# A change to a kernel

A Trainium2 kernel in raw Bass. Each change is traced through the code before it is run; then its result is given, and at the end why.

## The inputs

From the reference program:

~~~python
D_MODEL = 2048
BATCH = 1
SEQ = 512
DEPTH = 1
GRID_W = 64
CTX_LEN = 256
HEAD_DIM = 128
A_Q_HEADS = 6
A_KV_HEADS = 2
B_Q_HEADS = 6
B_KV_HEADS = 2
CONV_CH = D_MODEL - (A_Q_HEADS + B_Q_HEADS) * HEAD_DIM
CONV_WIDTH = 3
WINDOW = 128
Q_BLOCK = 128
ROPE_BASE = 10000.0
ROPE_PAIRS = HEAD_DIM // 4
NORM_EPS = 1e-6
NEG_INF = -1e30
ATTN_SCALE = HEAD_DIM ** -0.5
FFN_HIDDEN = ((8 * D_MODEL + 3 * 256 - 1) // (3 * 256)) * 256
KV_W_A = A_KV_HEADS * HEAD_DIM
KV_W_B = B_KV_HEADS * HEAD_DIM
OFF_AK = 0
OFF_AV = OFF_AK + KV_W_A
OFF_BK = OFF_AV + KV_W_A
OFF_BV = OFF_BK + KV_W_B
KV_COLS = OFF_BV + KV_W_B
OFF_AQ = KV_COLS
OFF_BQ = OFF_AQ + A_Q_HEADS * HEAD_DIM
OFF_CONV = OFF_BQ + B_Q_HEADS * HEAD_DIM
IN_COLS = OFF_CONV + 3 * CONV_CH
N_MOD = 6
kernel_name = "hybrid_parallel_groups_dit_block"
_drawn_inputs = setup_inputs
def setup_inputs(seed: int = 0) -> dict:
    key = jax.random.key(seed)
    ks = jax.random.split(key, 20)
    f32 = jnp.float32
    D, F, L = D_MODEL, FFN_HIDDEN, DEPTH
    def nrm(k, shape, scale):
        return jax.random.normal(k, shape, f32) * scale
    return {
        "x": nrm(ks[0], (BATCH, SEQ, D), 1.0),
        "c": nrm(ks[1], (BATCH, D), 1.0),
        "ctx": nrm(ks[2], (BATCH, CTX_LEN, D), 1.0),
        "c_ctx": nrm(ks[3], (D,), 1.0),
        "w_ada": nrm(ks[4], (L, D, N_MOD * D), D ** -0.5),
        "b_ada": nrm(ks[5], (L, N_MOD * D), 0.01),
        "g_mix_pre": 1.0 + nrm(ks[6], (L, D), 0.02),
        "g_mix_post": 1.0 + nrm(ks[7], (L, D), 0.02),
        "g_ffn_pre": 1.0 + nrm(ks[8], (L, D), 0.02),
        "g_ffn_post": 1.0 + nrm(ks[9], (L, D), 0.02),
        "w_in": nrm(ks[10], (L, D, IN_COLS), D ** -0.5),
        "q_norm": 1.0 + nrm(ks[11], (L, HEAD_DIM), 0.02),
        "k_norm": 1.0 + nrm(ks[12], (L, HEAD_DIM), 0.02),
        "sink": nrm(ks[13], (L, B_Q_HEADS), 1.0),
        "conv_w": nrm(ks[14], (L, CONV_WIDTH, CONV_CH), CONV_WIDTH ** -0.5),
        "w_out": nrm(ks[15], (L, D, D), D ** -0.5),
        "w_gate": nrm(ks[16], (L, D, F), D ** -0.5),
        "w_up": nrm(ks[17], (L, D, F), D ** -0.5),
        "w_down": nrm(ks[18], (L, F, D), F ** -0.5),
    }
def setup_inputs(seed=0):
    import zlib
    import numpy as np
    out = dict(_drawn_inputs(seed))
    spreads = {}
    factors = {'b_ada': 3.278,
     'g_mix_pre': 3.392,
     'g_mix_post': 4.75,
     'g_ffn_pre': 4.723,
     'g_ffn_post': 58.927,
     'q_norm': 35.022,
     'k_norm': 102.883,
     'sink': 8.0}
    for name, (base, spread) in spreads.items():
        noise = np.random.default_rng([zlib.crc32(name.encode()), seed]).standard_normal(out[name].shape)
        drawn = base * np.exp(spread * noise) if base else spread * noise
        out[name] = __import__('jax').numpy.asarray(drawn.astype(out[name].dtype))
    for name, factor in factors.items():
        out[name] = (out[name] * factor).astype(out[name].dtype)
    return out
~~~

## The kernel

This version passes the check below. Parts that the changes do not touch are left out, as marked.

~~~python
from contextlib import ExitStack
import concourse.bass as bass
from concourse import mybir
ALU = mybir.AluOpType
ACT = mybir.ActivationFunctionType
AX = mybir.AxisListType
F32 = mybir.dt.float32
F32R = mybir.dt.float32r
P = 128
D = 2048
KC = D // P
SEQ = 512
CTX = 256
TOK = SEQ + CTX
NQB = SEQ // P
HEADS = 12
A_HEADS = 6
GROUP = 3
FFN = 5632
# ... lines 20 to 22 left out
UCOLS = 256
UCH = 4
UNIT = UCH * UCOLS
RING = 4
ADA0_UNITS = 64
IN_JOBS = 16
OUT_JOBS = 8
GROUPS = FFN // (4 * P)
GROUP_UNITS = 24
U_IN = ADA0_UNITS
U_OUT = U_IN + 4 * IN_JOBS
U_FFN = U_OUT + 4 * OUT_JOBS
U_END = U_FFN + GROUPS * GROUP_UNITS
# ... lines 36 to 42 stand in the diff
R_QKV = R_C + 32768
R_STAGE = R_QKV + 49152
R_WHI = R_STAGE + 16384
R_WLO = R_WHI + 16384
# ... lines 47 to 50 left out
    return v % 2, ADA0_UNITS // 4 + v // 2 + 1
def ada_steps(u):
    if u < U_Q:
# ... lines 54 to 60 stand in the diff
    h, n = divmod(i, NQB)
    if h < A_HEADS:
        return 0, SEQ
    lo, hi = max(n - 1, 0), min(n + 2, NQB)
    return P * lo, P * (hi - lo)
def hybrid_block(nc, a, out):
    ctx = ExitStack()
    def sb(name, shape, at, dt=F32):
        return nc.alloc_sbuf_tensor_at(name, shape, dt, offset=at)
    def sem(name):
        return ctx.enter_context(nc.semaphore(name))
    with ctx:
        PS = ctx.enter_context(nc.psum_tensor("PS", [P, 8, 512], F32))
        psf = PS[:, :, :].rearrange("p b n -> p (b n)")
        xtok = sb("xtok", [P, 6, D], R_H)
        junk = sb("junk", [P, D], R_H + 49152)
        row4 = sb("row4", [4, 1024], R_H + 57344)
# ... lines 78 to 85 stand in the diff
        qsq = sb("qsq", [P, 2, SEQ], R_C + 4096)
        qsw = sb("qsw", [P, 2, SEQ], R_C + 8192)
        gpre = sb("gpre", [P, 4, SEQ], R_C)
        gpost = sb("gpost", [P, 4, SEQ], R_C + 8192)
# ... lines 90 to 103 stand in the diff
        stage = sb("stage", [P, RING, UNIT], R_STAGE)
        whi = sb("whi", [P, RING, UNIT], R_WHI, F32R)
        wlo = sb("wlo", [P, RING, UNIT], R_WLO, F32R)
        rows = sb("rows", [P, 2, P], R_ACC)
        acc = sb("acc", [P, 1024], R_ACC)
        sg = sb("sg", [P, 2, SEQ], R_ACC)
        at = [R_SMALL]
        def small(name, shape, dt=F32):
            n = 4
            for s in shape[1:]:
                n *= s
            t = sb(name, shape, at[0], dt)
            at[0] += (n + 31) // 32 * 32
            return t
        ident = small("ident", [P, P])
        ones = small("ones", [P, P])
# ... lines 120 to 126 left out
        sil = small("sil", [P, 32])
        silp = small("silp", [P, 64 + 124], F32R)
        msum = small("msum", [P, 32, 4])
        modc = small("modc", [P, 96])
        modx = small("modx", [P, 32])
# ... lines 132 to 137 stand in the diff
        rsum = small("rsum", [P, 48])
        rinv = small("rinv", [P, 48])
        esink = small("esink", [P, 48])
# ... lines 141 to 143 left out
        g_mix_pre, g_mix_post = colB[:, 0:16], colB[:, 16:32]
# ... lines 145 to 149 left out
        v_in = a["w_in"].rearrange("(k p) n -> p k n", p=P)
        v_out = a["w_out"].rearrange("(k p) n -> p k n", p=P)
        v_gate = a["w_gate"].rearrange("(k p) n -> p k n", p=P)
# ... lines 153 to 158 stand in the diff
        x2_in = sem("x2_in")
        stage_in = [sem(f"stage_in{s}") for s in range(RING)]
        ada_in = [sem(f"ada_in{s}") for s in range(2)]
# ... lines 162 to 167 left out
        lo_ready = sem("lo_ready")
        unit_used = sem("unit_used")
# ... lines 170 to 176 left out
        mods = sem("mods")
# ... lines 178 to 182 left out
        mod_add = sem("mod_add")
        bank_act = sem("bank_act")
        bank_dve = sem("bank_dve")
# ... lines 186 to 198 left out
        p_done = sem("p_done")
        es_done = sem("es_done")
        pn_done = sem("pn_done")
        pt_turned = sem("pt_turned")
        pt_lat = sem("pt_lat")
        pt_ctx = sem("pt_ctx")
# ... lines 205 to 218 stand in the diff
        gate_done = sem("gate_done")
        hid_done = sem("hid_done")
        hid_hi = sem("hid_hi")
        hid_lo = sem("hid_lo")
        facc_done = sem("facc_done")
# ... lines 224 to 234 stand in the diff
        def _(sp):
            def w_load(slot, src):
                sp.dma_start(stage[:, slot, :].rearrange("p (k n) -> p k n", k=UCH), src).then_inc(stage_in[slot], 16)
            for b in range(4):
                for k in range(KC):
                    u = 16 * b + k
                    if u >= RING:
                        sp.wait_ge(lo_ready, u - RING + 1)
                    sp.dma_start(stage[:, u % RING, :], v_ada[:, k, 1024 * b:1024 * b + 1024])\
                        .then_inc(stage_in[u % RING], 16)
            for q in range(2):
                sp.wait_ge(lo_ready, U_IN - 3 + q)
                w_load(q, v_in[:, 4 * q:4 * q + 4, 0:UCOLS])
            for q in (2, 3):
                sp.wait_ge(lo_ready, U_IN + q - 1)
                w_load(q % 2, v_in[:, 4 * q:4 * q + 4, 0:UCOLS])
            with sp.Fori(1, IN_JOBS) as j:
                for q in range(4):
                    sp.wait_ge(lo_ready, U_IN - 1 + q + 4 * j)
# ... lines 254 to 261 stand in the diff
                r = 0
                for pair in range(2):
                    for w in (v_gate, v_up):
                        for q in range(4):
                            sp.wait_ge(lo_ready, U_FFN - 3 + r + GROUP_UNITS * g)
                            w_load(r % RING, w[:, 4 * q:4 * q + 4, bass.ds(512 * g + UCOLS * pair, UCOLS)])
                            r += 1
                for d in range(8):
                    sp.wait_ge(lo_ready, U_FFN - 3 + r + GROUP_UNITS * g)
                    w_load(r % RING, v_down[:, bass.ds(4 * g, 4), UCOLS * d:UCOLS * d + UCOLS])
# ... lines 272 to 283 stand in the diff
            nc.gpsimd.memset(silp[:, :].bitcast(F32), 0.0).then_inc(setup, 1)
            pool.wait_ge(lo_ready, ADA0_UNITS)
            for k in range(KC):
# ... lines 287 to 289 left out
            with pool.Fori(1, 8) as b:
                for k in range(KC):
# ... lines 292 to 297 stand in the diff
                return nc.scalar.activation(dst, src, ACT.Copy)
            def split_hi(u, slot, count):
                act.wait_ge(stage_in[slot], 16 * count)
                act.wait_ge(unit_used, u - RING + 1)
                copy_(whi[:, u % RING, :], stage[:, slot, :]).then_inc(hi_ready, 1)
            def sqrt_(use, dst, src):
                act.wait_ge(rms, RSQRT_STEPS * use + 1)
                nc.scalar.activation(dst, src, ACT.Sqrt).then_inc(rms, 1)
            ld = lambda dst, src: act.dma_start(dst, src).then_inc(const_in, 16)
# ... lines 307 to 323 left out
            for t in range(6):
                src = a["x"][P * t:P * t + P, :] if t < 4 else a["ctx"][P * (t - 4):P * (t - 4) + P, :]
# ... lines 326 to 441 left out
            def exp_item(i):
# ... lines 443 to 451 left out
                nc.scalar.activation(prob[i % 3][:, 512 - w:TOK], psf[:, s0 + 512 - w:s0 + TOK], ACT.Exp,
                                     bias=nb[:, i:i + 1], scale=sc, accum_out=rsum[:, i:i + 1]).then_inc(p_done, 1)
                if h >= A_HEADS:
                    nc.scalar.activation(esink[:, i:i + 1], sinkc[:, h - A_HEADS:h - A_HEADS + 1], ACT.Exp,
                                         bias=nb[:, i:i + 1]).then_inc(es_done, 1)
# ... lines 457 to 464 left out
            def keep_o_hi(h):
                act.wait_ge(o_done, h + 1)
                copy_(hhi[:, h, :], PS[:, 6 + h % 2, :]).then_inc(o_hi, 1)
# ... lines 468 to 473 left out
                    keep_o_hi(i // 4 - 1)
            keep_o_hi(HEADS - 1)
# ... lines 476 to 487 stand in the diff
                    split_hi(u, *slot_in(u))
                else:
# ... lines 490 to 508 stand in the diff
                        act.wait_ge(unit_used, U_FFN + 1 + r + GROUP_UNITS * g)
                        act.wait_ge(hid_lo, 4 * g + 2 * half)
                        for s in range(2):
                            nc.scalar.activation(sg[:, s, :], PS[:, s, :], ACT.Silu).then_inc(gate_done, 1)
                    def upper(half):
                        for s in range(2):
                            act.wait_ge(hid_done, 4 * g + 2 * half + s + 1)
                            copy_(hidhi[:, 2 * half + s, :], sg[:, s, :]).then_inc(hid_hi, 1)
                    if r in (3, 11):
# ... lines 518 to 523 stand in the diff
                        copy_(whi[:, r % RING, :], stage[:, r % RING, :]).then_inc(hi_ready, 1)
# ... lines 525 to 543 stand in the diff
            def link(ins):
                own[0] += 1
                ins.then_inc(dchain, 1)
                dve.wait_ge(dchain, own[0])
            def split_lo(u, slot):
                dve.wait_ge(hi_ready, u + 1)
                nc.vector.tensor_tensor(wlo[:, u % RING, :], stage[:, slot, :], whi[:, u % RING, :].bitcast(F32),
                                        ALU.subtract).then_inc(lo_ready, 1)
            def rsqrt_head(use, dst, sums, n):
                nc.vector.tensor_scalar(dst, sums, 1.0 / n, EPS, ALU.mult, ALU.add).then_inc(rms, 1)
            def rsqrt_tail(use, mean, root, tmp):
                n = RSQRT_STEPS * use + 2
                steps = (
                    lambda: nc.vector.reciprocal(root, root),
                    lambda: nc.vector.tensor_tensor(tmp, root, root, ALU.mult),
                    lambda: nc.vector.tensor_tensor(tmp, tmp, mean, ALU.mult),
                    lambda: nc.vector.tensor_scalar(tmp, tmp, -0.5, 1.5, ALU.mult, ALU.add),
                    lambda: nc.vector.tensor_tensor(root, root, tmp, ALU.mult),
                )
                for step in steps:
                    dve.wait_ge(rms, n)
                    step().then_inc(rms, 1)
                    n += 1
                dve.wait_ge(rms, n)
# ... lines 568 to 623 left out
            def ada_step():
                n = seen[0]
# ... lines 626 to 632 stand in the diff
                    dve.wait_ge(ada_used, n)
                if k == 0:
                    nc.vector.tensor_scalar(acc[:], w, sil[:, k:k + 1], None, ALU.mult).then_inc(ada_used, 1)
# ... lines 636 to 638 left out
            def mod_block(b):
                dve.wait_ge(ada_sum, b + 1)
                nc.vector.tensor_tensor(modc[:, 32 + 8 * b:40 + 8 * b], PS[:, 6, 0:8],
                                        bA[:, 32 + 8 * b:40 + 8 * b], ALU.add).then_inc(mod_add, 1)
# ... lines 643 to 701 left out
            for u in range(U_IN + 4, U_OUT + 4):
# ... lines 703 to 735 left out
                    conv(1)
                if e == U_Q + 48:
# ... lines 738 to 743 stand in the diff
            for c in range(4):
                dve.wait_ge(o_hi, c + 1)
                dve.wait_ge(conv_y, c + 1)
                nc.vector.tensor_tensor(hlo[:, 12 + c, :], gpre[:, c, :], hhi[:, 12 + c, :].bitcast(F32),
                                        ALU.subtract).then_inc(o_lo, 1)
# ... lines 749 to 787 left out
            def keep_o_lo(h):
                dve.wait_ge(o_hi, 4 + h + 1)
                nc.vector.tensor_tensor(hlo[:, h, :], PS[:, 6 + h % 2, :], hhi[:, h, :].bitcast(F32), ALU.subtract)\
                    .then_inc(o_lo, 1)
            for i in range(4 * HEADS + LAG):
                if i < 4 * HEADS:
                    row_max(i)
                if 1 <= i <= 4 * HEADS:
                    normalise(i - 1)
                if i >= LAG:
                    keep_pt(i - LAG)
# ... lines 799 to 875 stand in the diff
                        half = r // 8
                        dve.wait_ge(unit_used, U_FFN + 1 + r + GROUP_UNITS * g)
                        for s in range(2):
                            dve.wait_ge(gate_done, 4 * g + 2 * half + s + 1)
                            nc.vector.tensor_tensor(sg[:, s, :], PS[:, 2 + s, :], sg[:, s, :], ALU.mult)\
                                .then_inc(hid_done, 1)
                        for s in range(2):
                            dve.wait_ge(hid_hi, 4 * g + 2 * half + s + 1)
                            nc.vector.tensor_tensor(hidlo[:, 2 * half + s, :], sg[:, s, :],
                                                    hidhi[:, 2 * half + s, :].bitcast(F32), ALU.subtract)\
                                .then_inc(hid_lo, 1)
                    if r >= 16:
                        d = r - 16
                        dve.wait_ge(unit_used, U_FFN + 1 + r + GROUP_UNITS * g)
                        for s in range(2):
                            y = facc[:, 2 * d + s, :]
                            nc.vector.tensor_tensor(y, PS[:, 2 * (d % 2) + s, :], y, ALU.add)\
# ... lines 893 to 898 stand in the diff
                                                whi[:, r % RING, :].bitcast(F32), ALU.subtract).then_inc(lo_ready, 1)
            with dve.Fori(0, GROUPS - 1) as g:
                ffn(g, False)
# ... lines 902 to 922 stand in the diff
            def three(dst, w, x, start, stop):
                (w_hi, w_lo), (x_hi, x_lo) = w, x
                mm(dst, w_hi, x_hi, start=start, stop=False)
                mm(dst, w_hi, x_lo, start=False, stop=False)
                return mm(dst, w_lo, x_hi, start=False, stop=stop)
# ... lines 928 to 934 left out
            def turn_rows(b):
                pe.wait_ge(row_kept, b + 1)
                for q in range(8):
                    n = 4 * (8 * b + q)
                    last = nc.tensor.transpose(PS[:, 6, n:n + 4], row4[:, P * q:P * q + P], ident[0:4, 0:4])
# ... lines 940 to 966 left out
            def ada_reduce(b):
                pe.wait_ge(ada_used, 16 * b + 16)
                pe.wait_ge(mod_add, b)
                for q in range(8):
                    last = mm(PS[:, 6, q:q + 1], acc[:, P * q:P * q + P], ones[:, 0:1], start=True, stop=True)
                last.then_inc(ada_sum, 1)
# ... lines 973 to 992 left out
            def v_units(b):
                for q in range(4):
                    u = U_IN + 8 * b + 4 + q
                    pe.wait_ge(lo_ready, u + 1)
                    for i in range(UCH):
# ... lines 998 to 1000 left out
                        for t in range(6):
# ... lines 1002 to 1005 left out
                            last = three(PS[:, 3 + t // 2, UCOLS * (t % 2):UCOLS * (t % 2) + UCOLS], x, w,
# ... lines 1007 to 1015 left out
            def banks_empty(n_act, n_dve):
                pe.wait_ge(bank_act, n_act)
                pe.wait_ge(bank_dve, n_dve)
# ... lines 1019 to 1023 left out
            v_units(1)
            banks_empty(8, 4)
            def product(banks, slot, q, first, last_, x=(hhi, hlo), chunk_ready=None):
# ... lines 1027 to 1033 stand in the diff
                return last
            def q_sum(j):
                pe.wait_ge(qsq_made, 2 * j + 2)
                for s in range(2):
                    for n in range(NQB):
                        c = NQB * (2 * j + s) + n
                        last = mm(PS[:, 7, c:c + 1], qsq[:, s, P * n:P * n + P], ones[:, 0:1], start=True, stop=True)
                last.then_inc(qsum, 1)
# ... lines 1042 to 1071 left out
            def turn(i):
# ... lines 1073 to 1080 left out
                for k in range(2):
                    last = nc.tensor.transpose(PS[:, 5, P * k:P * k + P], prob[i % 3][:, 512 + P * k:640 + P * k], ident[:])
                last.then_inc(pt_turned, 1)
            def values(h):
# ... lines 1085 to 1087 left out
                if h == 0:
                    pe.wait_ge(mod_add, 6)
                if h >= 2:
                    pe.wait_ge(o_lo, 4 + h - 1)
                o = PS[:, 6 + h % 2, :]
                mm(o, vv[:, 4, P * kv:P * kv + P], pt[:, h % 2, 4, :], start=True, stop=False)
                mm(o, vv[:, 5, P * kv:P * kv + P], pt[:, h % 2, 5, :], start=False, stop=False)
                for k in range(4):
                    q0, q1 = (0, SEQ) if h < A_HEADS else (P * max(k - 1, 0), P * min(k + 2, NQB))
# ... lines 1097 to 1176 stand in the diff
    inv = np.power(10000.0, -np.arange(pairs) / pairs).astype(np.float32)
    t = np.arange(SEQ)
    place = (t // grid_w, t % grid_w)
# ... lines 1180 to 1211 left out
~~~

## The check

Each version is built for the chip and then run in the instruction-level simulator with its race detector on. The run must end, and the outputs must be finite and agree with the reference within bounds. A version can fail by a data race, a semaphore race, a deadlock, NaN or inf, wrong values, a read of memory that it has not written, or a refusal by the build. The simulator fills memory that was never written with NaN and refuses most reads of bytes that still belong to an earlier tile. The race detector takes semaphore waits and drains, with what follows from them, as order. Queue order serves between TensorE's matmuls and transposes, except in the row-tile case below; on another engine it does not order a compute instruction's write after an earlier compute instruction's read, whatever the distance. It also counts as data races, when nothing orders them, two engines on one PSUM bank and 32-partition quadrant, reads included; two matmuls from different row tiles of one tiling mode into one bank and quadrant; and two Pool instructions in which different Q7 cores both read or both write the same 16 partitions, the cores being counted from each operand's start partition. A wait on an engine's compute instruction covers its earlier compute instructions. Most reads of SBUF or PSUM bytes last written under another tensor's name are refused, padding included.

## Change 1, to the kernel above

~~~diff
--- before.py
+++ after.py
@@ -36,7 +36,7 @@
 U_Q = U_IN + 16
 RSQRT_STEPS = 7
 LAG = 2
-H2_BUF = (6, 7, 1)
+OUT_ORDER = (3, 0, 1, 2)
 BASE = 16512
 R_H = BASE
 R_C = R_H + 65536
@@ -54,7 +54,9 @@
         return (3, 3, 2)[(u - U_IN - RING) % 3]
     if u < U_OUT:
         return (2, 1, 1, 1, 2, 1, 1, 1, 2, 1, 1, 2)[(u - U_Q) % 12]
-    return int(u < U_FFN)
+    if U_OUT + 5 <= u < U_OUT + 29:
+        return (2, 1, 1)[(u - U_OUT - 5) % 3]
+    return 0
 def ffn_fills(slot):
     return ADA0_UNITS // 4 + (2 * (IN_JOBS + OUT_JOBS) if slot < 2 else 0)
 def key_window(i):
@@ -78,8 +80,8 @@
         hhi = sb("hhi", [P, KC, SEQ], R_H, F32R)
         hlo = sb("hlo", [P, KC, SEQ], R_H + 32768, F32R)
         tsq = sb("tsq", [P, 2, SEQ], R_H)
-        tst = sb("tst", [P, 4, SEQ], R_H + 4096)
-        ostage = sb("ostage", [P, 2, NQB, 512], R_H + 16384)
+        fsum = sb("fsum", [P, SEQ], R_H + 4096)
+        otok = sb("otok", [P, NQB, D], R_H + 32768)
         chi = sb("chi", [P, KC, CTX], R_C, F32R)
         clo = sb("clo", [P, KC, CTX], R_C + 16384, F32R)
         qraw = sb("qraw", [P, 2, SEQ], R_C)
@@ -90,14 +92,16 @@
         zpad = sb("zpad", [P, 4, SEQ + 2], R_C + 16384)
         pt = sb("pt", [P, 2, 6, SEQ], R_C)
         prob = [sb(f"prob{n}", [P, TOK], R_C + 24576 + 3072 * n) for n in range(2)]
-        yT = sb("yT", [P, KC, SEQ], R_C)
+        ytok = sb("ytok", [P, NQB, D], R_C)
         xT = sb("xT", [P, KC, TOK], R_QKV)
         qT = sb("qT", [P, HEADS, SEQ], R_QKV)
         kT = sb("kT", [P, 4, TOK], R_QKV + 24576)
         vv = sb("vv", [P, 6, 512], R_QKV + 36864)
         ktmp = sb("ktmp", [P, 8, TOK], R_QKV)
         xtok2 = sb("xtok2", [P, NQB, D], R_QKV)
-        jst = sb("jst", [P, 8, SEQ], R_QKV + 32768)
+        grow = sb("grow", [P, D], R_QKV + 32768)
+        h2t = sb("h2t", [P, 3, SEQ], R_QKV + 32768)
+        diag = sb("diag", [P, KC, P], R_QKV + 40960)
         facc = sb("facc", [P, KC, SEQ], R_QKV)
         hidhi = sb("hidhi", [P, 4, SEQ], R_QKV + 32768, F32R)
         hidlo = sb("hidlo", [P, 4, SEQ], R_QKV + 40960, F32R)
@@ -132,6 +136,9 @@
         gain = small("gain", [P, 5, KC])
         xss = small("xss", [P, 4, 6])
         qss = small("qss", [P, 4, 24])
+        yss = small("yss", [P, NQB, OUT_JOBS])
+        tss = small("tss", [P, 3, 4, NQB])
+        ysq = small("ysq", [P, UCOLS])
         sinkc = small("sinkc", [P, A_HEADS])
         mx = small("mx", [P, 48])
         nb = small("nb", [P, 48])
@@ -153,6 +160,7 @@
         v_up = a["w_up"].rearrange("(k p) n -> p k n", p=P)
         v_down = a["w_down"].rearrange("(k p) n -> p k n", p=P)
         o_tok = out.rearrange("(t p) n -> p t n", p=P)
+        facc_tok = facc[:, :, :].rearrange("p (c t) n -> p c t n", c=4)
         const_in = sem("const_in")
         mask_in = sem("mask_in")
         x_in = [sem(f"x_in{t}") for t in range(6)]
@@ -205,14 +213,16 @@
         o_done = sem("o_done")
         o_hi = sem("o_hi")
         o_lo = sem("o_lo")
+        g_diag = sem("g_diag")
+        g_row = sem("g_row")
+        g_kept = sem("g_kept")
         y_sq = sem("y_sq")
-        y_sqsum = sem("y_sqsum")
-        y_stat = sem("y_stat")
-        x2_turned = sem("x2_turned")
-        x1_u = sem("x1_u")
+        y_gated = sem("y_gated")
         x1_done = sem("x1_done")
         x1_sq = sem("x1_sq")
-        x1_sum = sem("x1_sum")
+        x1_diag = sem("x1_diag")
+        facc_zero = sem("facc_zero")
+        h2_turned = sem("h2_turned")
         h2_t = sem("h2_t")
         h2_hi = sem("h2_hi")
         h2_lo = sem("h2_lo")
@@ -224,11 +234,12 @@
         f_sq = sem("f_sq")
         f_sqsum = sem("f_sqsum")
         f_stat = sem("f_stat")
-        f_out = sem("f_out")
-        o_turned = sem("o_turned")
-        o_act = sem("o_act")
-        o_dve = sem("o_dve")
-        stored = [sem(f"stored{s}") for s in range(2)]
+        f_scaled = sem("f_scaled")
+        f_turned = sem("f_turned")
+        f_kept_act = sem("f_kept_act")
+        f_kept_dve = sem("f_kept_dve")
+        o_made = sem("o_made")
+        stored = sem("stored")
         block = ctx.enter_context(nc.Block())
         N_CONST = 3 + 4 + 4 + 3 + 4
         @block.sync
@@ -254,8 +265,10 @@
                     w_load(q % 2, v_in[:, 4 * q:4 * q + 4, bass.ds(j * UCOLS, UCOLS)])
             with sp.Fori(0, OUT_JOBS) as j:
                 for q in range(4):
+                    k = UCH * OUT_ORDER[q]
+                    src = v_out[:, k:k + UCH, bass.ds(j * UCOLS, UCOLS)]
                     sp.wait_ge(lo_ready, U_OUT - 1 + q + 4 * j)
-                    w_load(q % 2, v_out[:, 4 * q:4 * q + 4, bass.ds(j * UCOLS, UCOLS)])
+                    w_load(q % 2, src)
             sp.wait_ge(lo_ready, U_FFN)
             sp.wait_ge(ada_used, 128)
             def ffn_loads(g):
@@ -272,12 +285,10 @@
                     r += 1
             with sp.Fori(0, GROUPS) as g:
                 ffn_loads(g)
-            for c in range(4):
-                sp.wait_ge(o_act, 2 * c + 2)
-                sp.wait_ge(o_dve, 2 * c + 2)
-                sp.dma_start(o_tok[:, :, 512 * c:512 * c + 512], ostage[:, c % 2]).then_inc(stored[c % 2], 16)
-            sp.wait_ge(stored[0], 32)
-            sp.wait_ge(stored[1], 32)
+            for t in range(NQB):
+                sp.wait_ge(o_made, 2 * t + 2)
+                sp.dma_start(o_tok[:, t, :], otok[:, t, :]).then_inc(stored, 16)
+            sp.wait_ge(stored, 16 * NQB)
         @block.gpsimd
         def _(pool):
             nc.gpsimd.memset(ones[:], 1.0).then_inc(setup, 1)
@@ -292,6 +303,8 @@
                     pool.wait_ge(ada_used, k - 1 + 16 * b)
                     pool.dma_start(stage[:, 2 + k % 2, :], v_ada[:, k, bass.ds(4096 + 1024 * b, 1024)])\
                         .then_inc(ada_in[k % 2], 16)
+            pool.wait_ge(x1_done, NQB)
+            nc.gpsimd.memset(facc[:, :, :].rearrange("p c n -> p (c n)"), 0.0).then_inc(facc_zero, 1)
         @block.scalar
         def _(act):
             def copy_(dst, src):
@@ -476,12 +489,15 @@
             for t in range(NQB):
                 act.dma_start(xtok2[:, t, :], a["x"][P * t:P * t + P, :]).then_inc(x2_in, 16)
             def y_squares(j):
-                for s in range(2):
-                    n = 2 * j + s
-                    act.wait_ge(bank_dve, 4 + n + 1)
-                    if n >= 2:
-                        act.wait_ge(y_sqsum, n - 1)
-                    nc.scalar.activation(jst[:, s, :], yT[:, n, :], ACT.Square).then_inc(y_sq, 1)
+                for t in range(NQB):
+                    act.wait_ge(bank_dve, 4 + 2 * j + t // 2 + 1)
+                    if j or t:
+                        act.wait_ge(y_sq, NQB * j + t)
+                    nc.scalar.activation(ysq[:], ytok[:, t, UCOLS * j:UCOLS * j + UCOLS], ACT.Square,
+                                         accum_out=yss[:, t, j:j + 1]).then_inc(y_sq, 1)
+            def keep_gate_row(c):
+                act.wait_ge(g_row, c + 1)
+                copy_(grow[:, 512 * c:512 * c + 512], PS[:, 6 + c % 2, :]).then_inc(g_kept, 1)
             for u in range(U_OUT + 4, U_FFN + 4):
                 e = u - 3
                 if u < U_FFN:
@@ -490,19 +506,41 @@
                     act.wait_ge(stage_in[u - U_FFN], 16 * (ffn_fills(u - U_FFN) + 1))
                     act.wait_ge(unit_used, e)
                     copy_(whi[:, u % RING, :], stage[:, u - U_FFN, :]).then_inc(hi_ready, 1)
+                if e in (U_OUT + 3, U_OUT + 4):
+                    keep_gate_row(2 * (e - U_OUT - 3))
+                    keep_gate_row(2 * (e - U_OUT - 3) + 1)
                 if (e - U_OUT) % 4 == 0:
                     y_squares((e - U_OUT) // 4 - 1)
-            sqrt_(4, jst[:, 4, :], jst[:, 3, :])
+            sqrt_(4, tss[:, 0, 2, :], tss[:, 0, 1, :])
+            for t in range(NQB):
+                act.wait_ge(x1_done, t + 1)
+                if t:
+                    act.wait_ge(x1_sq, t)
+                nc.scalar.activation(junk[:], ytok[:, t, :], ACT.Square, accum_out=tss[:, 1, 0, t:t + 1])\
+                    .then_inc(x1_sq, 1)
+            sqrt_(5, tss[:, 1, 2, :], tss[:, 1, 1, :])
             for j in range(KC):
-                act.wait_ge(x1_done, j + 1)
-                if j >= 2:
-                    act.wait_ge(x1_sum, j - 1)
-                nc.scalar.activation(jst[:, j % 2, :], yT[:, j, :], ACT.Square).then_inc(x1_sq, 1)
-            sqrt_(5, jst[:, 4, :], jst[:, 3, :])
-            for j in range(KC):
+                act.wait_ge(h2_turned, j + 1)
+                if j >= 3:
+                    act.wait_ge(h2_lo, j - 2)
+                nc.scalar.activation(h2t[:, j % 3, :], PS[:, 4 + j % 2, :], ACT.Identity, bias=modc[:, 48 + j:49 + j],
+                                     scale=gain[:, 3, j:j + 1]).then_inc(h2_t, 1)
                 act.wait_ge(h2_t, j + 1)
-                nc.scalar.activation(hhi[:, j, :], jst[:, H2_BUF[j % 3], :], ACT.Identity, bias=modc[:, 48 + j:49 + j])\
-                    .then_inc(h2_hi, 1)
+                copy_(hhi[:, j, :], h2t[:, j % 3, :]).then_inc(h2_hi, 1)
+            def squares(d):
+                act.wait_ge(unit_used, U_END - 8)
+                for j in (2 * d, 2 * d + 1):
+                    act.wait_ge(facc_done, 16 * (GROUPS - 1) + j + 1)
+                    if j >= 2:
+                        act.wait_ge(f_sqsum, j - 1)
+                    nc.scalar.activation(tsq[:, j % 2, :], facc[:, j, :], ACT.Square).then_inc(f_sq, 1)
+                    act.wait_ge(f_sq, j + 1)
+                    nc.scalar.activation(facc[:, j, :], facc[:, j, :], ACT.Copy, scale=gain[:, 4, j:j + 1])\
+                        .then_inc(f_scaled, 1)
+            def keep_f(c):
+                act.wait_ge(f_turned, c + 1)
+                for t in range(2):
+                    copy_(facc_tok[:, c, t, :], PS[:, 4 + t, :]).then_inc(f_kept_act, 1)
             def ffn(g, last):
                 for r in range(GROUP_UNITS):
                     def silu(half):
@@ -518,6 +556,10 @@
                         silu(r // 8)
                     if r in (7, 15):
                         upper(r // 8)
+                    if last and r >= 16:
+                        squares(r - 16)
+                        if r in (18, 20, 22):
+                            keep_f(r // 2 - 9)
                     if not (last and r >= GROUP_UNITS - RING):
                         act.wait_ge(stage_in[r % RING], 16 * (ffn_fills(r % RING) + r // RING + 2) + 96 * g)
                         act.wait_ge(unit_used, U_FFN + 1 + r + GROUP_UNITS * g)
@@ -525,19 +567,7 @@
             with act.Fori(0, GROUPS - 1) as g:
                 ffn(g, False)
             ffn(GROUPS - 1, True)
-            act.wait_ge(unit_used, U_END - 8)
-            for j in range(KC):
-                act.wait_ge(facc_done, 16 * GROUPS + j + 1)
-                if j >= 2:
-                    act.wait_ge(f_sqsum, j - 1)
-                nc.scalar.activation(tsq[:, j % 2, :], facc[:, j, :], ACT.Square).then_inc(f_sq, 1)
-            sqrt_(6, tst[:, 1, :], tst[:, 0, :])
-            for c in range(4):
-                act.wait_ge(o_turned, c + 1)
-                if c >= 2:
-                    act.wait_ge(stored[c % 2], 16)
-                for t in range(2):
-                    copy_(ostage[:, c % 2, t, :], PS[:, 4 * (c % 2) + t, :]).then_inc(o_act, 1)
+            sqrt_(6, tss[:, 2, 2, :], tss[:, 2, 1, :])
         @block.vector
         def _(dve):
             own = [0]
@@ -626,7 +656,7 @@
                 b, k = divmod(n, KC)
                 seen[0] += 1
                 w = stage[:, 2 + n % 2, :]
-                if k == 0 and b:
+                if k == 0 and b not in (0, 6):
                     mod_block(b - 1)
                 dve.wait_ge(ada_in[n % 2], 16 * (n // 2 + 1))
                 if n:
@@ -738,6 +768,8 @@
                     z_job(11)
                 for _ in range(ada_steps(u)):
                     ada_step()
+                if u == U_OUT + 2:
+                    mod_block(5)
                 split_lo(u, slot_in(u)[0])
             conv(2)
             conv(3)
@@ -799,77 +831,76 @@
                 if i % 4 == 0 and i > 4:
                     keep_o_lo(i // 4 - 2)
             keep_o_lo(HEADS - 1)
+            def gate_diag():
+                dve.wait_ge(mod_add, 2)
+                nc.vector.tensor_tensor(gain[:, 2, :], modc[:, 32:48], g_mix_post, ALU.mult).then_inc(mods, 1)
+                dve.wait_ge(mods, 5)
+                for k in range(KC):
+                    ins = nc.vector.tensor_scalar(diag[:, k, :], ident[:], gain[:, 2, k:k + 1], None, ALU.mult)
+                    if k % 4 == 3:
+                        ins.then_inc(g_diag, 1)
             def y_job(j):
                 dve.wait_ge(unit_used, U_OUT + 4 * j + 4)
                 for s in range(2):
-                    nc.vector.tensor_copy(yT[:, 2 * j + s, :], PS[:, 2 * (j % 2) + s, :]).then_inc(bank_dve, 1)
-            def y_sums(j):
-                for s in range(2):
-                    n = 2 * j + s
-                    dve.wait_ge(y_sq, n + 1)
-                    if n == 0:
-                        nc.vector.tensor_copy(jst[:, 2, :], jst[:, 0, :]).then_inc(y_sqsum, 1)
-                    else:
-                        dve.wait_ge(y_sqsum, n)
-                        nc.vector.tensor_tensor(jst[:, 2, :], jst[:, 2, :], jst[:, s, :], ALU.add)\
-                            .then_inc(y_sqsum, 1)
+                    nc.vector.tensor_copy(ytok[:, 2 * s:2 * s + 2, UCOLS * j:UCOLS * j + UCOLS],
+                                          PS[:, 2 * (j % 3) + s, :].rearrange("p (t n) -> p t n", t=2))\
+                        .then_inc(bank_dve, 1)
+            def y_gate(j):
+                dve.wait_ge(y_sq, NQB * j + NQB)
+                dve.wait_ge(g_kept, j // 2 + 1)
+                y = ytok[:, :, UCOLS * j:UCOLS * j + UCOLS]
+                g = grow[:, UCOLS * j:UCOLS * j + UCOLS].unsqueeze(1).broadcast_to([P, NQB, UCOLS])
+                nc.vector.tensor_tensor(y, y, g, ALU.mult).then_inc(y_gated, 1)
+            gate_diag()
             for u in range(U_OUT + 4, U_FFN + 4):
                 e = u - 3
                 if (e - U_OUT) % 4 == 0:
                     y_job((e - U_OUT) // 4 - 1)
-                if (e - U_OUT) % 4 == 1 and e > U_OUT + 4:
-                    y_sums((e - U_OUT) // 4 - 1)
+                if (e - U_OUT) % 4 == 2 and e > U_OUT + 4:
+                    y_gate((e - U_OUT) // 4 - 1)
                 for _ in range(ada_steps(u)):
                     ada_step()
+                if u == U_OUT + 29:
+                    mod_block(7)
                 split_lo(u, slot_in(u)[0] if u < U_FFN else u - U_FFN)
-            y_sums(OUT_JOBS - 1)
-            mod_block(7)
             dve.wait_ge(mod_add, 8)
-            nc.vector.tensor_tensor(gain[:, 2, :], modc[:, 32:48], g_mix_post, ALU.mult).then_inc(mods, 1)
             nc.vector.scalar_tensor_tensor(gain[:, 3, :], modc[:, 64:80], 1.0, g_ffn_pre, ALU.add, ALU.mult)\
                 .then_inc(mods, 1)
             nc.vector.tensor_tensor(gain[:, 4, :], modc[:, 80:96], g_ffn_post, ALU.mult).then_inc(mods, 1)
-            dve.wait_ge(mods, 7)
-            dve.wait_ge(y_stat, 1)
-            rsqrt_head(4, jst[:, 3, :], PS[:, 6, :], D)
-            rsqrt_tail(4, jst[:, 3, :], jst[:, 4, :], jst[:, 5, :])
-            for j in range(KC + 1):
-                if j < KC:
-                    if j >= 2:
-                        dve.wait_ge(x1_done, j - 1)
-                    nc.vector.scalar_tensor_tensor(jst[:, 6 + j % 2, :], yT[:, j, :], gain[:, 2, j:j + 1],
-                                                   jst[:, 4, :], ALU.mult, ALU.mult).then_inc(x1_u, 1)
-                if j:
-                    dve.wait_ge(x1_u, j)
-                    dve.wait_ge(x2_turned, j)
-                    nc.vector.tensor_tensor(yT[:, j - 1, :], PS[:, 4 + (j - 1) % 2, :], jst[:, 6 + (j - 1) % 2, :],
-                                            ALU.add).then_inc(x1_done, 1)
-            dve.wait_ge(x1_sum, KC)
-            rsqrt_head(5, jst[:, 3, :], PS[:, 7, :], D)
+            y_gate(OUT_JOBS - 1)
+            link(nc.vector.tensor_reduce(tss[:, 0, 0, :], yss[:, :, :], AX.X, ALU.add))
+            rsqrt_head(4, tss[:, 0, 1, :], tss[:, 0, 0, :], D)
+            rsqrt_tail(4, tss[:, 0, 1, :], tss[:, 0, 2, :], tss[:, 0, 3, :])
+            dve.wait_ge(y_gated, OUT_JOBS)
+            dve.wait_ge(x2_in, 16 * NQB)
+            for t in range(NQB):
+                nc.vector.scalar_tensor_tensor(ytok[:, t, :], ytok[:, t, :], tss[:, 0, 2, t:t + 1], xtok2[:, t, :],
+                                               ALU.mult, ALU.add).then_inc(x1_done, 1)
+            dve.wait_ge(x1_sq, NQB)
+            rsqrt_head(5, tss[:, 1, 1, :], tss[:, 1, 0, :], D)
+            rsqrt_tail(5, tss[:, 1, 1, :], tss[:, 1, 2, :], tss[:, 1, 3, :])
+            for t in range(NQB):
+                nc.vector.tensor_scalar(diag[:, t, :], ident[:], tss[:, 1, 2, t:t + 1], None, ALU.mult)\
+                    .then_inc(x1_diag, 1)
             for j in range(KC):
-                nc.vector.memset(facc[:, j, :], 0.0).then_inc(facc_done, 1)
-            rsqrt_tail(5, jst[:, 3, :], jst[:, 4, :], jst[:, 5, :])
-            for j in range(KC + 1):
-                if j < KC:
-                    if j >= 3:
-                        dve.wait_ge(h2_lo, j - 2)
-                    nc.vector.scalar_tensor_tensor(jst[:, H2_BUF[j % 3], :], yT[:, j, :], gain[:, 3, j:j + 1],
-                                                   jst[:, 4, :], ALU.mult, ALU.mult).then_inc(h2_t, 1)
-                if j:
-                    dve.wait_ge(h2_hi, j)
-                    nc.vector.scalar_tensor_tensor(hlo[:, j - 1, :], jst[:, H2_BUF[(j - 1) % 3], :],
-                                                   modc[:, 47 + j:48 + j], hhi[:, j - 1, :].bitcast(F32),
-                                                   ALU.add, ALU.subtract).then_inc(h2_lo, 1)
+                dve.wait_ge(h2_hi, j + 1)
+                nc.vector.tensor_tensor(hlo[:, j, :], h2t[:, j % 3, :], hhi[:, j, :].bitcast(F32), ALU.subtract)\
+                    .then_inc(h2_lo, 1)
+            dve.wait_ge(facc_zero, 1)
             def f_sums(d):
                 for s in range(2):
                     n = 2 * d + s
                     dve.wait_ge(f_sq, n + 1)
                     if n == 0:
-                        nc.vector.tensor_copy(tst[:, 3, :], tsq[:, 0, :]).then_inc(f_sqsum, 1)
+                        nc.vector.tensor_copy(fsum[:], tsq[:, 0, :]).then_inc(f_sqsum, 1)
                     else:
                         dve.wait_ge(f_sqsum, n)
-                        nc.vector.tensor_tensor(tst[:, 3, :], tst[:, 3, :], tsq[:, s, :], ALU.add)\
+                        nc.vector.tensor_tensor(fsum[:], fsum[:], tsq[:, s, :], ALU.add)\
                             .then_inc(f_sqsum, 1)
+            def keep_f(c):
+                dve.wait_ge(f_turned, c + 1)
+                for t in (2, 3):
+                    nc.vector.tensor_copy(facc_tok[:, c, t, :], PS[:, 4 + t, :]).then_inc(f_kept_dve, 1)
             def ffn(g, last):
                 for r in range(GROUP_UNITS):
                     if r in (7, 15):
@@ -893,6 +924,8 @@
                                 .then_inc(facc_done, 1)
                         if last and d:
                             f_sums(d - 1)
+                        if last and d in (2, 4, 6):
+                            keep_f(d // 2 - 1)
                     if not (last and r >= GROUP_UNITS - RING):
                         dve.wait_ge(hi_ready, U_FFN + RING + 1 + r + GROUP_UNITS * g)
                         nc.vector.tensor_tensor(wlo[:, r % RING, :], stage[:, r % RING, :],
@@ -902,21 +935,20 @@
             ffn(GROUPS - 1, True)
             f_sums(7)
             dve.wait_ge(f_stat, 1)
-            rsqrt_head(6, tst[:, 0, :], PS[:, 4, :], D)
-            rsqrt_tail(6, tst[:, 0, :], tst[:, 1, :], tst[:, 2, :])
-            def keep_out(c):
-                dve.wait_ge(o_turned, c + 1)
-                if c >= 2:
-                    dve.wait_ge(stored[c % 2], 16)
-                for t in (2, 3):
-                    nc.vector.tensor_copy(ostage[:, c % 2, t, :], PS[:, 4 * (c % 2) + t, :]).then_inc(o_dve, 1)
-            for j in range(KC):
-                link(nc.vector.scalar_tensor_tensor(facc[:, j, :], facc[:, j, :], gain[:, 4, j:j + 1], tst[:, 1, :],
-                                                    ALU.mult, ALU.mult))
-                nc.vector.tensor_tensor(facc[:, j, :], facc[:, j, :], yT[:, j, :], ALU.add).then_inc(f_out, 1)
-                if j % 4 == 1 and j > 4:
-                    keep_out(j // 4 - 1)
-            keep_out(3)
+            rsqrt_head(6, tss[:, 2, 1, :], PS[:, 0, 0:NQB], D)
+            rsqrt_tail(6, tss[:, 2, 1, :], tss[:, 2, 2, :], tss[:, 2, 3, :])
+            dve.wait_ge(f_kept_act, 6)
+            dve.wait_ge(f_kept_dve, 6)
+            dve.wait_ge(f_turned, 4)
+            for t in range(NQB):
+                r1 = tss[:, 2, 2, t:t + 1]
+                x1 = ytok[:, t, :]
+                nc.vector.scalar_tensor_tensor(otok[:, t, 0:1536].rearrange("p (c n) -> p c n", c=3),
+                                               facc_tok[:, 0:3, t, :], r1,
+                                               x1[:, 0:1536].rearrange("p (c n) -> p c n", c=3),
+                                               ALU.mult, ALU.add).then_inc(o_made, 1)
+                nc.vector.scalar_tensor_tensor(otok[:, t, 1536:D], PS[:, 4 + t, :], r1, x1[:, 1536:D],
+                                               ALU.mult, ALU.add).then_inc(o_made, 1)
         @block.tensor
         def _(pe):
             mm = nc.tensor.matmul
@@ -1027,7 +1059,7 @@
                 for i in range(UCH):
                     k = UCH * q + i
                     if chunk_ready:
-                        chunk_ready(i)
+                        chunk_ready(k)
                     for s in range(2):
                         last = three(PS[:, banks + s, :], wt(slot, i, s), (x[0][:, k, :], x[1][:, k, :]),
                                      first and i == 0, last_ and i == UCH - 1)
@@ -1097,80 +1129,120 @@
                     last = mm(o[:, q0:q1], vv[:, k, P * kv:P * kv + P], pt[:, h % 2, k, q0:q1], start=False,
                               stop=(k == 3))
                 last.then_inc(o_done, 1)
+            def out_unit(banks, q):
+                k0 = UCH * OUT_ORDER[q]
+                for i in range(UCH):
+                    k = k0 + i
+                    w = (whi[:, q, UCOLS * i:UCOLS * i + UCOLS], wlo[:, q, UCOLS * i:UCOLS * i + UCOLS])
+                    for t in range(NQB):
+                        o = (hhi[:, k, P * t:P * t + P], hlo[:, k, P * t:P * t + P])
+                        last = three(PS[:, banks + t // 2, UCOLS * (t % 2):UCOLS * (t % 2) + UCOLS], o, w,
+                                     (q, i, t % 2) == (0, 0, 0), (q, i, t % 2) == (3, UCH - 1, 1))
+                last.then_inc(unit_used, 1)
+            def first_out_unit(q, chunks):
+                pe.wait_ge(lo_ready, U_OUT + 1 + q)
+                pe.wait_ge(o_lo, chunks)
+                out_unit(0, q)
+            def gate_row(c):
+                pe.wait_ge(g_diag, c + 1)
+                if c >= 2:
+                    pe.wait_ge(g_kept, c - 1)
+                for i in range(4):
+                    last = mm(PS[:, 6 + c % 2, P * i:P * i + P], ones[:], diag[:, 4 * c + i, :], start=True, stop=True)
+                last.then_inc(g_row, 1)
             for i in range(4 * HEADS + LAG):
                 if i < 4 * HEADS:
                     scores(i)
                 if i % 4 == 2 and i > 4:
                     values(i // 4 - 1)
+                if i == 4 * HEADS + 1:
+                    pe.wait_ge(p_done, 4 * HEADS)
+                    first_out_unit(0, 4)
                 if i >= LAG:
                     turn(i - LAG)
+            first_out_unit(1, 4 + 4)
             values(HEADS - 1)
-            pe.wait_ge(o_lo, 4 + HEADS)
-            pe.wait_ge(p_done, 4 * HEADS)
-            with pe.Fori(0, 2) as i4:
-                for r in range(4):
-                    pe.wait_ge(bank_dve, 2 + 2 * r + 8 * i4)
+            first_out_unit(2, 4 + 8)
+            gate_row(0)
+            gate_row(1)
+            first_out_unit(3, 4 + HEADS)
+            gate_row(2)
+            gate_row(3)
+            pe.wait_ge(g_kept, 4)
+            pe.wait_ge(pt_lat, 4 * HEADS)
+            pe.wait_ge(pt_ctx, 4 * HEADS)
+            with pe.Fori(0, 2) as i3:
+                for r in range(3):
+                    if r == 2:
+                        pe.wait_ge(bank_dve, 4 + 2 + 6 * i3)
                     for q in range(4):
-                        n = 4 * r + q
-                        pe.wait_ge(lo_ready, U_OUT + 1 + n + 16 * i4)
-                        product(2 * (r % 2), n % RING, q, q == 0, q == 3).then_inc(unit_used, 1)
-                        if n == 13:
-                            ada_reduce(6 + i4)
-            def turn_x(j):
+                        pe.wait_ge(lo_ready, U_OUT + 5 + 4 * r + q + 12 * i3)
+                        out_unit(2 * ((r + 1) % 3), q)
+                    if r == 2:
+                        ada_reduce(6 + i3)
+            for q in range(4):
+                pe.wait_ge(lo_ready, U_FFN - 3 + q)
+                out_unit(2, q)
+            def turn_x1(j):
                 if j >= 2:
-                    pe.wait_ge(x1_done, j - 1)
+                    pe.wait_ge(h2_t, j - 1)
                 for t in range(NQB):
-                    last = nc.tensor.transpose(PS[:, 4 + j % 2, P * t:P * t + P], xtok2[:, t, P * j:P * j + P], ident[:])
-                last.then_inc(x2_turned, 1)
-            pe.wait_ge(x2_in, 64)
-            turn_x(0)
-            turn_x(1)
-            pe.wait_ge(y_sqsum, KC)
-            pe.wait_ge(mod_add, 8)
-            mm(PS[:, 6, :], ones[:], jst[:, 2, :], start=True, stop=True).then_inc(y_stat, 1)
-            for j in range(KC):
+                    last = mm(PS[:, 4 + j % 2, P * t:P * t + P], ytok[:, t, P * j:P * j + P], diag[:, t, :],
+                              start=True, stop=True)
+                last.then_inc(h2_turned, 1)
+            def h2_chunk(j):
                 if j + 2 < KC:
-                    turn_x(j + 2)
-                pe.wait_ge(x1_sq, j + 1)
-                mm(PS[:, 7, :], ones[:], jst[:, j % 2, :], start=(j == 0), stop=(j == KC - 1)).then_inc(x1_sum, 1)
-            def ffn(g):
+                    turn_x1(j + 2)
+                pe.wait_ge(h2_lo, j + 1)
+            pe.wait_ge(x1_diag, NQB)
+            turn_x1(0)
+            turn_x1(1)
+            def turn_f(c):
+                pe.wait_ge(f_scaled, 4 * c + 4)
+                if c:
+                    pe.wait_ge(f_kept_act, 2 * c)
+                    pe.wait_ge(f_kept_dve, 2 * c)
+                for t in range(NQB):
+                    for i in range(4):
+                        last = nc.tensor.transpose(PS[:, 4 + t, P * i:P * i + P],
+                                                   facc[:, 4 * c + i, P * t:P * t + P], ident[:])
+                last.then_inc(f_turned, 1)
+            def ffn(g, first=False, last=False):
                 r = 0
                 for job in range(4):
                     if job < 2:
-                        pe.wait_ge(facc_done, 14 + 2 * job + 16 * g)
+                        if not first:
+                            pe.wait_ge(facc_done, 16 * g - 2 + 2 * job)
                     elif job == 2:
                         pe.wait_ge(gate_done, 2 + 4 * g)
                     else:
                         pe.wait_ge(hid_done, 2 + 4 * g)
                     for q in range(4):
                         pe.wait_ge(lo_ready, U_FFN + 1 + r + GROUP_UNITS * g)
-                        if job == 0:
-                            pe.wait_ge(h2_lo, UCH * q + UCH)
-                        product(2 * (job % 2), r % RING, q, q == 0, q == 3).then_inc(unit_used, 1)
+                        product(2 * (job % 2), r % RING, q, q == 0, q == 3, (hhi, hlo),
+                                h2_chunk if first and job == 0 else None).then_inc(unit_used, 1)
                         r += 1
                 for d in range(8):
                     if d == 0:
                         pe.wait_ge(gate_done, 4 + 4 * g)
                     elif d >= 2:
-                        pe.wait_ge(facc_done, 16 + 2 * (d - 1) + 16 * g)
+                        pe.wait_ge(facc_done, 2 * (d - 1) + 16 * g)
                     pe.wait_ge(lo_ready, U_FFN + 1 + r + GROUP_UNITS * g)
                     product(2 * (d % 2), r % RING, 0, True, True, (hidhi, hidlo),
                             (lambda i: pe.wait_ge(hid_lo, 1 + i + 4 * g)) if d == 0 else None).then_inc(unit_used, 1)
                     r += 1
-            with pe.Fori(0, GROUPS) as g:
+                    if last and d in (2, 4, 6):
+                        turn_f(d // 2 - 1)
+            pe.wait_ge(bank_dve, 4 + 2 * OUT_JOBS)
+            ffn(0, first=True)
+            with pe.Fori(1, GROUPS - 1) as g:
                 ffn(g)
+            ffn(GROUPS - 1, last=True)
+            turn_f(3)
             pe.wait_ge(f_sqsum, KC)
-            mm(PS[:, 4, :], ones[:], tst[:, 3, :], start=True, stop=True).then_inc(f_stat, 1)
-            for c in range(4):
-                pe.wait_ge(f_out, 4 * c + 4)
-                if c >= 2:
-                    pe.wait_ge(o_act, 2 * (c - 1))
-                    pe.wait_ge(o_dve, 2 * (c - 1))
-                for t in range(NQB):
-                    for i in range(4):
-                        last = nc.tensor.transpose(PS[:, 4 * (c % 2) + t, P * i:P * i + P],
-                                                   facc[:, 4 * c + i, P * t:P * t + P], ident[:])
-                last.then_inc(o_turned, 1)
+            for t in range(NQB):
+                last = mm(PS[:, 0, t:t + 1], fsum[:, P * t:P * t + P], ones[:, 0:1], start=True, stop=True)
+            last.then_inc(f_stat, 1)
 def shape_constants():
     import numpy as np
     grid_w, pairs = 64, P // 4
~~~

### Trace

1. Diff, in order.
- Constants: `OUT_ORDER` replaces `H2_BUF`; `ada_steps` past U_OUT is now (2,1,1) over 24 units.
- Buffers: `fsum`, `otok`, `ytok`, `grow`, `h2t`, `diag` replace `tst`, `ostage`, `yT`, `jst`; small `yss`, `tss`, `ysq` are added.
- Semaphores: g_diag, g_row, g_kept, y_gated, x1_diag, facc_zero, h2_turned, f_scaled, f_turned, f_kept_*, o_made, one `stored`.
- SP: w_out order and stores. Pool: memset of `facc`.
- ACT: token-major squares, gate rows, h2, FFN tail.
- DVE: gate_diag, y_job, y_gate, x1, hlo, tail; mod_block moved.
- PE: `chunk_ready(k)`, out_unit, gate_row, turn_x1, turn_f, ffn counts.

2. Ada count. Steps before U_OUT: 12 units at 8 per three = 32, plus 48 units at 16 per twelve = 64, so 96. The new 24 units add 32, giving 128, as the pool issues. Does a mod_block hang? mod_block(5) moves from step 96 at u=U_OUT to U_OUT+2, later in DVE order, so what satisfied it still does. mod_block(6) runs in step 112 at u=U_OUT+17; ada_reduce(6) needs unit 15 (lo_ready U_OUT+16, met) and ada_used 112 (reached at U_OUT+16). mod_block(7) at U_OUT+29 needs ada_reduce(7), after unit 27, with ada_used 128 from U_OUT+28. No cycle.

3. Out units inside attention. At i=49 PE waits `p_done` 48 and writes banks 0 and 1. Can exp 47 wait on a later turn? `prob[i % 3]` is the buffer last held by item 44, turned at i=46, already issued. OUT_ORDER gives chunks 12..15, then heads 0..3, 4..7, 8..11, with o_lo at 4, 8, 12, 16. keep_o_lo(h) brings o_lo to 5+h, so the waits cover exactly those chunks. SP loads the same permutation.

4. Does gate_row(0) overwrite head 10 in bank 6, since PE has only waited o_lo 14? It waits `g_diag`, which DVE increments in gate_diag, after keep_o_lo(11). That covers DVE's reads, and DVE had waited o_hi for ACT's. Closed by `pe.wait_ge(g_diag, c + 1)`. `diag` overlays `vv`, whose last reader, values(11), precedes through o_done and o_hi. gate_row(2) waits g_kept 1, met by ACT at u=U_OUT+6.
   ACT's order: split_hi(U_OUT+7) needs first_out_unit(3), which waits no g_kept; then rows 2 and 3 are kept.

5. Bank rotation. Jobs use bank pairs 0, 2, 4 by j%3. Job 3 explicitly waits bank_dve 6, job 6 waits 12. Job 4 reuses banks 2 and 3 with no bank_dve wait: is y_job(1) ordered? Its unit 16 waits lo_ready U_OUT+17, from DVE u=U_OUT+16; y_job(1) issued at u=U_OUT+11. A wait on a compute instruction covers the engine's earlier compute instructions. Job 5 (u=20 against y_job(2) at 15) and job 7 (u=28 against y_job(4) at 23) close likewise. Job 2 in bank 4 follows the pt_lat and pt_ctx waits.

6. Accumulation. Only t=0 and t=2 of the first chunk set start. The Trainium skill's PSUM page says start clears the bits of the whole bank, and a matmul without it overwrites where they are clear; t=1's columns are therefore overwritten first, then added. gate_row and turn_x1 start on each column block but never accumulate.

7. ytok. y_job copies bank 2*(j%3)+s as two 256-column halves to tokens 2s and 2s+1, matching out_unit. It overlays pt and prob; PE finished those reads before unit_used U_OUT+4. y_squares(j) waits bank_dve 4+2j+t//2+1; y_gate waits y_sq 4j+4 and g_kept j//2+1. y_gate(0) runs at u=9, y_squares(0) at ACT u=7: no cycle. `ysq` rewrites wait y_sq.

8. x1 and h2. The `mods` wait of 5 fits: the old code waited 7 after three increments, so 4 came before. gain 3 and 4 lose their mods wait; does ACT read gain 3 unordered? It waits h2_turned, after x1_diag, a later DVE instruction. `junk` covers hlo chunks 8..11: PE finished before x1, and DVE writes hlo after x1_sq 4. h2t overlays grow, last read by y_gate(7), also before x1_diag. h2t slot reuse waits h2_lo j-2; bank reuse waits h2_t j-1.
   turn_x1(j+2) sits inside FFN unit job 0. Does ACT starve, as its h2 loop precedes later splits? Units 0..3 are already split, and all sixteen chunks fall in them. `chunk_ready(k)` equals i for the hid_lo lambda, where q=0.

9. facc. Pool memsets after x1_done 4, so xtok2 has been read; DVE waits facc_zero before its first add. Counts drop by 16: job 0 waits 16g-2, job 1 waits 16g, d waits 2(d-1)+16g, each the prior evacuation of that bank pair. Group 0 waits bank_dve 20.

10. Last group. ACT squares(0) at r=16 needs facc d=0, whose unit was split at r=12. At r=17 ACT's j=2 needs f_sqsum 1, from DVE f_sums(0) at r=17. turn_f(0) after d=2 needs f_scaled 4, from r=16 and 17. Both keep_f(0) follow at r=18; DVE f_sums(1), which feeds squares(2), stands before its keep_f. Last trip: squares(7) needs f_sqsum 14, which f_sums(6) gives at r=23. turn_f(3) then needs 16 scaled.
    Square precedes the in-place scale, ordered by `act.wait_ge(f_sq, j + 1)`. keep_f writes chunks 4c+t after f_turned, hence after PE read all four; ACT takes banks 4 and 5, DVE 6 and 7.

11. Tail. tsq and fsum overlay hhi, read last by unit r=15: unit_used U_END-8 covers it. f_stat goes in bank 0 after f_sqsum 16. otok overlays hlo, dead by f_turned. The final ops wait f_kept 6 and 6, f_turned 4, and read x1 from the intact ytok. SP stores at o_made 2t+2.

12. Operands. The broadcast tensor_tensor, Copy with a per-partition scale and PSUM input with an SBUF addend fit their engines. Small tensors grow by 128+192+1024 = 1344 bytes; the total cannot be formed because the region bounds and several small tensors are left out.

13. Weighing. No fault was found. The riskiest access is job 4's reuse of banks 2 and 3 without its own bank wait, closed by lo_ready U_OUT+17 covering y_job(1). Remaining doubt lies in space and builder checks on unprinted lines. The forecast is a pass.

Verdict before the run: it passes the check (chance of passing: 82 in 100).

### Result

The version passed the check.

## Why change 1 passed

A near version deadlocked:

~~~text
DeadlockException: Deadlock detected!
simulate(): machine quiescent with 42 timeline(s) still parked — deadlock:
  core 0 I-11061: parked on SemWait { wait: SyncWait { sync_type: semaphore, id: 121, ant_name: Some("lo_ready"), wait_mode: sem_ge_reg, wait_value: None, wait_reg: Some("SP_tmp_312") }, receive_overhead_ns: 0 }
  core 0 I-11083: parked on SemWait { wait: SyncWait { sync_type: semaphore, id: 134, ant_name: Some("ada_used"), wait_mode: sem_ge_reg, wait_value: None, wait_reg: Some("Pool_tmp_570") }, receive_overhead_ns: 8 }
[cut]
~~~

From that version to this one:

~~~diff
--- before.py
+++ after.py
@@ -266,7 +266,8 @@
             with sp.Fori(0, OUT_JOBS) as j:
                 for q in range(4):
+                    k = UCH * OUT_ORDER[q]
+                    src = v_out[:, k:k + UCH, bass.ds(j * UCOLS, UCOLS)]
                     sp.wait_ge(lo_ready, U_OUT - 1 + q + 4 * j)
-                    k = UCH * OUT_ORDER[q]
-                    w_load(q % 2, v_out[:, k:k + UCH, bass.ds(j * UCOLS, UCOLS)])
+                    w_load(q % 2, src)
             sp.wait_ge(lo_ready, U_FFN)
             sp.wait_ge(ada_used, 128)
@@ -656,5 +657,5 @@
                 seen[0] += 1
                 w = stage[:, 2 + n % 2, :]
-                if k == 0 and b:
+                if k == 0 and b not in (0, 6):
                     mod_block(b - 1)
                 dve.wait_ge(ada_in[n % 2], 16 * (n // 2 + 1))
@@ -768,4 +769,6 @@
                 for _ in range(ada_steps(u)):
                     ada_step()
+                if u == U_OUT + 2:
+                    mod_block(5)
                 split_lo(u, slot_in(u)[0])
             conv(2)
~~~

PE's `values(0)` waits `pe.wait_ge(mod_add, 6)`, and only `mod_block(5)` on DVE brings the sixth increment. The old `int(u < U_FFN)` put ada step 96, with its `mod_block(5)`, at u = U_OUT, inside the DVE loop that precedes attention. The new `ada_steps` gives 0 until U_OUT+5; 32 + 64 = 96 steps (0 to 95) come earlier, so step 96 falls in the second loop, after `keep_o_lo(HEADS - 1)`.

The near version left `mod_block(5)` tied to step 96. PE then stops at `values(0)`, at i = 6 before `turn(4)`. DVE never finishes attention, so it never reaches the block that PE awaits.

The message names neither of these engines in its uncut part. It shows `SP_tmp_312` waiting on `lo_ready` and `Pool_tmp_570` on `ada_used`. These are likely followers: DVE has made U_OUT+4 splits, so SP stops at U_OUT+5, and with 96 ada steps used Pool stops wanting 97.

This version excludes b = 6 in `b not in (0, 6)` and calls `mod_block(5)` at `u == U_OUT + 2`, before attention. The rule comes from the code: an increment must not sit behind work that waits for it.

On a chip. No chip run of this version is shown, and a pass in the simulator leaves that open.

The trace in hindsight. The forecast was right. Step 2 came nearest: it placed `mod_block(5)` at U_OUT+2 and asked whether its own wait is met. It checked only that direction; `values(0)` and `mod_add` 6 never appear in the trace, so the main risk was closed by half. Step 2 also rested on `ada_reduce(5)`, whose call is left out, and step 12 left the space total open; the pass settles both for the build and the simulator.

To carry over. When background steps are re-paced so that a block falls on the other side of a phase, check who waits for that block's increment as well as what the block waits for.
